# A change to a kernel

A Trainium2 kernel in raw Bass. Each change is traced through the code before it is run; then its result is given, and at the end why.

## The inputs

From the reference program:

~~~python
D_MODEL = 1024
BATCH = 1
SEQ = 1024
DEPTH = 1
GRID_W = 64
CTX_LEN = 256
HY_WIDTH = D_MODEL // 4
NA_HEAD_DIM = 64
NA_WIDTH = D_MODEL // 2
NA_HEADS = NA_WIDTH // NA_HEAD_DIM
LRU_WIDTH = D_MODEL // 4
LRU_BLOCKS = 4
MIX_WIDTH = HY_WIDTH + NA_WIDTH + LRU_WIDTH
IN_WIDTH = 3 * HY_WIDTH + 3 * NA_WIDTH + 2 * LRU_WIDTH
HY_ORDER = 2
HY_SHORT_CONV = 3
HY_BANDS = 16
HY_EMB = 2 * HY_BANDS + 1
HY_FILTER_HIDDEN = 64
HY_FAST_DECAY = 0.3
HY_SLOW_DECAY = 1.5
HY_DECAY_TARGET = 1e-2
NA_WIN_ROWS = 8
NA_WIN_COLS = 16
NA_COL_BLOCK = 16
NA_KEY_COLS = 32
LRU_CONV = 4
LRU_C = 8.0
D_FF = -(-8 * D_MODEL // (3 * 256)) * 256
RMS_EPS = 1e-6
NEG_INF = -1e30
kernel_name = 'hybrid_hyena_natten_rglru_diffusion_block'
~~~

The reference program's inputs, by name, type and shape:

~~~text
x: float32 [1, 1024, 1024]
c: float32 [1, 1024]
ctx: float32 [1, 256, 1024]
c_ctx: float32 [1024]
ada_w: float32 [1, 1024, 6144]
ada_b: float32 [1, 6144]
g_mix_pre: float32 [1, 1024]
g_mix_post: float32 [1, 1024]
g_ffn_pre: float32 [1, 1024]
g_ffn_post: float32 [1, 1024]
w_in: float32 [1, 1024, 2816]
w_out: float32 [1, 1024, 1024]
hy_conv_w: float32 [1, 3, 768]
hy_conv_b: float32 [1, 768]
hy_f_w1: float32 [1, 33, 64]
hy_f_b1: float32 [1, 64]
hy_f_w2: float32 [1, 64, 64]
hy_f_b2: float32 [1, 64]
hy_f_w3: float32 [1, 64, 1024]
hy_f_freq: float32 [1, 2, 64]
hy_bias: float32 [1, 2, 256]
na_rpb: float32 [1, 8, 15, 31]
lru_conv_w: float32 [1, 4, 256]
lru_conv_b: float32 [1, 256]
lru_wa: float32 [1, 2, 4, 64, 64]
lru_ba: float32 [1, 2, 256]
lru_wi: float32 [1, 2, 4, 64, 64]
lru_bi: float32 [1, 2, 256]
lru_lam: float32 [1, 2, 256]
ffn_w_gu: float32 [1, 1024, 5632]
ffn_w_down: float32 [1, 2816, 1024]
~~~

## The kernel

This version passes the check below. Parts that the changes do not touch are left out, as marked.

~~~python
import math
from contextlib import ExitStack
import numpy as np
import concourse.bass as bass
from concourse import mybir
F32 = mybir.dt.float32
F32R = mybir.dt.float32r
ALU = mybir.AluOpType
ACT = mybir.ActivationFunctionType
AX = mybir.AxisListType.X
ds = bass.ds
P = 128
D = 1024
SEQ = 1024
CTX = 256
# ... lines 16 to 25 left out
ALL = CTX + SEQ
# ... lines 27 to 33 left out
RAD = 8
# ... lines 35 to 52 left out
HALVES = ((CTX, CTX + HALF), (CTX + HALF, ALL))
# ... lines 54 to 56 left out
    for fi in range(2, len(FEATS)):
# ... lines 58 to 60 left out
FIRST = [min(j for j, job in enumerate(JOBS) if job[0] == fi) for fi in range(len(FEATS))]
LAST = [max(j for j, job in enumerate(JOBS) if job[0] == fi) for fi in range(len(FEATS))]
GATES_AFTER = {7: 0, 8: 1, 11: 2, 13: 3}
PAIRS = ((0, 4), (2, 6), (1, 5), (3, 7))
FORWARD_AT = {23: (0, 0), 24: (0, 1), 38: (1, 0), 39: (1, 1)}
INVERSE_AT = {35: (0, 0), 36: (0, 1), 50: (1, 0), 51: (1, 1)}
# ... lines 67 to 69 left out
def host_tables():
    t = np.arange(SEQ)
    g = np.arange(P)
    ktab = np.zeros((P, 6, RAD, P))
    for m in range(2):
        f, s = (g, -1.0) if m == 0 else (255 - g, 1.0)
        for i, (r, j) in enumerate(TAPS):
# ... lines 77 to 85 left out
    th = np.stack([np.pi * (((8 * a[:, None] + b) * (2 * a[None, :] + 1)) % 4096) / 2048 for b in range(RAD)])
# ... lines 87 to 109 left out
    return {
        "ktab": np.ascontiguousarray(ktab.reshape(P, 6 * SEQ).astype(np.float32)),
        "selc": np.ascontiguousarray(selc.astype(np.float32)),
        "ftab": np.ascontiguousarray(ftab.reshape(P, RAD * 2 * P).astype(np.float32)),
        "itab": np.ascontiguousarray(itab.reshape(P, RAD * 2 * P).astype(np.float32)), "zfeat": np.ascontiguousarray(z),
# ... lines 115 to 126 left out
def blocks():
    out = []
    for kind, (rb, cols, local_first) in enumerate(TABLES):
# ... lines 130 to 137 left out
LAST_USE = [max(i for i, b in enumerate(BLOCKS_Q) if b[2] == kind) for kind in range(6)]
def program(nc, A, out):
    ctx = ExitStack()
    with ctx:
        base = 16512
        def at(name, off, shape, dt=F32):
            return nc.alloc_sbuf_tensor_at(name, [P] + list(shape), dt, offset=base + off)
        def sem(name):
            return ctx.enter_context(nc.semaphore(name))
        P_HY, P_Q, P_KV, P_XG, H_, S_, SM = 24576, 49152, 65536, 116736, 124928, 157696, 206848
# ... lines 148 to 151 left out
        p_hy = at("p_hy", P_HY, [6, SEQ])
        p_q = at("p_q", P_Q, [4, SEQ])
        p_kv = at("p_kv", P_KV, [10, ALL])
# ... lines 155 to 157 left out
        ha_hi = at("ha_hi", H_, [KT, ALL], F32R)
        ha_lo = at("ha_lo", H_ + 40960, [KT, ALL], F32R)
        xm = at("xm", H_ + 40960, [KT, ALL])
        eo = at("eo", P_HY, [RAD, 2, 2 * HY])
        eo_lo = at("eo_lo", P_HY, [RAD, 2, 2 * HY], F32R)
        eo_hi = at("eo_hi", 57344, [RAD, 2, 2 * HY], F32R)
# ... lines 164 to 169 left out
        kmax = [at(f"kmax{r}", H_ + a, [2 * HY]) for r, a in enumerate((22528, 24576, 8192, 30720))]
        hb_row = [at("hb_row0", H_ + 8192, [2 * HY], F32R), at("hb_row1", H_ + 3072, [2 * HY], F32R)]
        one_row = at("one_row", H_ + 18432, [P], F32R)
        kabs = [at("kabs0", H_, [2, 2 * HY]), at("kabs1", H_ + 4096, [2, 2 * HY])]
        arow = at("arow", H_ + 26624, [2, HALF])
        zf = at("zf", H_, [SEQ])
        farg = at("farg", H_ + 4096, [HALF])
        fturn = at("fturn", H_ + 6144, [HALF])
        h1 = at("h1", H_ + 8192, [HALF])
        h2f = at("h2f", H_ + 10240, [HALF])
        w3s = at("w3s", H_ + 12288, [2, 2, HY])
        w3eo = at("w3eo", H_ + 16384, [2, 2, HY])
        w12 = at("w12", H_ + 20480, [2, 64])
        rowsA = at("rowsA", H_ + 20992, [P])
        rowsB = at("rowsB", H_ + 21504, [P])
        rowsC = at("rowsC", H_ + 22016, [P])
        hrow = at("hrow", 122880, [2 * HY])
        dec = at("dec", S_ + 40960, [KT, HY])
        xin = [at(f"xin{r}", a, [D]) for r, a in enumerate((90112, 94208, 98304, 102400, 114688, 118784))]
        late_tiles = [at("late0", H_ + 30720, [2, ALL]), at("late1", H_ + 71680, [2, ALL])]
        def xin_all(n):
            return late_tiles[n - 8][:, :, 6 * P:10 * P] if n >= 8 else xin[n % 6][:].rearrange("p (a c) -> p a c", a=2)
        def xin_cols(n, k):
            return xin_all(n)[:, k // 4, (k % 4) * P:(k % 4 + 1) * P]
        xstat = [at(f"xstat{r}", a, [D]) for r, a in enumerate((S_ + 32768, S_ + 36864, H_ + 12288))]
        V_ = P_KV + 20480
        l_u = [at("l_u0", V_, [ALL]), at("l_u1", V_ + 5120, [ALL])]
        l_r = [at("l_r0", P_KV, [ALL]), at("l_r1", V_ + 10240, [ALL])]
        l_i = [at("l_i0", P_KV + 5120, [ALL]), at("l_i1", V_ + 15360, [ALL])]
        l_a = [at("l_a0", P_KV + 10240, [ALL]), at("l_a1", P_Q, [ALL])]
# ... lines 200 to 205 stand in the diff
        tabs = at("tabs", XR_ + 2048, [4, 2, P])
        kf0 = [at("kf0", V_, [6, 2, HY]), at("kf0b", XR_ + 6144, [2, 2, HY])]
        kf1 = at("kf1", P_Q, [RAD, 2, HY])
        mix_hy = at("mix_hy", P_HY, [2, SEQ])
        kh = [at("kh0", 0, [ALL], F32R), at("kh1", H_, [ALL], F32R)]
        kl = [at("kl0", 5120, [ALL], F32R), at("kl1", H_ + 5120, [ALL], F32R)]
        qh = [at("qh0", H_ + 18432, [8, P], F32R), at("qh1", H_ + 10240, [8, P], F32R)]
        ql = [at("ql0", H_ + 22528, [8, P], F32R), at("ql1", H_ + 14336, [8, P], F32R)]
        gt = [at("gt0", 17920, [2, 16, 32]), at("gt1", H_ + 26624, [2, 16, 32])]
        mask = at("mask", 10240, [6 * KROWS * 32 - 4 * KROWS * 8])
        arow1 = at("arow1", H_ + 30720, [2, P])
        tb = [at("tb0", S_ + 36864, [T_COLS]), at("tb1", V_, [T_COLS])]
        vtm = at("vtm", S_, [4, 18, P])
        ada1 = at("ada1x", V_ + 10752, [2, D])
        pr = at("pr", P_KV + 40960, [2, 2, 640])
        pT = at("pT", P_HY + 8192, [2, 2, 5, P])
        zpad = at("zpad", H_ + 26624, [BIAS_R * BIAS_C])
        x1h = [at("x1a", S_, [KT, HALF]), at("x1b", S_ + 16384, [KT, HALF])]
        yo = [at("yo0", H_, [KT, HALF]), at("yo1", P_KV + 16384, [KT, HALF])]
        hm_hi = [at(f"hm_hi{k}", P_KV + 2048 * k, [HALF], F32R) for k in range(KT)]
        hm_lo = [at(f"hm_lo{k}", 81920 + 2048 * k if k < 2 else H_ + 14336 + 2048 * k, [HALF], F32R) for k in range(KT)]
        xr2 = [at("xr2", P_HY + 8192, [4, D]), at("xr3", P_HY + 24576, [4, D])]
        yd = at("yd", S_ + 32768, [4, D])
        hb3_hi = at("hb3_hi", S_ + 32768, [KT, HALF], F32R)
        hb3_lo = at("hb3_lo", P_KV + 32768, [KT, HALF], F32R)
        ysq = at("ysq", S_ + 16384, [HALF])
        yacc = at("yacc", S_ + 18432, [HALF])
        x1sq = at("x1sq", H_ + 16384, [KT, HALF])
        grow = at("grow", S_ + 4096, [D])
        x1t0 = [at("x1t0", S_ + 8192, [2, D]), at("x1t1", H_ + 8192, [2, D])]
        a_hi = at("a_hi", P_HY, [FT, HALF], F32R)
        a_lo = at("a_lo", P_HY + 45056, [FT, HALF], F32R)
        F0 = P_HY + 90112
        wl_hi = [at(f"wl_hi{n}", P_HY + 4096 * n, [D], F32R) for n in range(LATE)]
        wl_lo = [at(f"wl_lo{n}", P_HY + 45056 + 4096 * n, [D], F32R) for n in range(LATE)]
# ... lines 241 to 243 left out
        u0 = at("u0", P_HY, [KT, HALF])
        u1 = at("u1", S_ + 32768, [KT, HALF])
        sq1 = at("sq1", P_KV, [KT, HALF])
        T_OFF = (40960, 57344, 73728, 24576, 90112)
        t_hi = [at(f"t_hi{r}", a, [4, HALF], F32R) for r, a in enumerate(T_OFF)]
        t_lo = [at(f"t_lo{r}", a + 8192, [4, HALF], F32R) for r, a in enumerate(T_OFF)]
# ... lines 250 to 304 left out
        ps = ctx.enter_context(nc.psum_tensor("ps", [P, 8, 512], F32))
# ... lines 306 to 309 left out
        id_ld, colc_ps, ada_mm, arow_ok, k_e, nrow_ok, k_max = [sem(n) for n in ("id_ld", "colc_ps", "ada_mm", "arow_ok", "k_e", "nrow_ok", "k_max")]
# ... lines 311 to 313 left out
        spec = nc.dram_tensor("spec", (2, RAD, P, 2, HY), F32, kind="Internal").ap()
        lraw_ld = [sem("lraw_ld0"), sem("lraw_ld1")]
        lfree = [sem("lfree0"), sem("lfree1")]
        lhi, llo, ljob, x_r, k_bias, e_lod, v_ed = [sem(n) for n in ("lhi", "llo", "ljob", "x_r", "k_bias", "e_lod", "v_ed")]
        kraw_ld = [sem("kraw_ld0"), sem("kraw_ld1")]
        khi, klo, kjob, kv_rd, kv_ok, k_acc, e_hi, e_lo, x_lod = [
            sem(n) for n in ("khi", "klo", "kjob", "kv_rd", "kv_ok", "k_acc", "e_hi", "e_lo", "x_lod")]
        f1_ps, f1_cp, f1_ev, p_ok, v_ok, i2_ps, tab_ld = [sem(n) for n in ("f1_ps", "f1_cp", "f1_ev", "p_ok", "v_ok", "i2_ps", "tab_ld")]
        kspec_ld = [sem("kspec_ld0"), sem("kspec_ld1")]
        par_ld, flt_ld, dec_ld = sem("par_ld"), sem("flt_ld"), sem("dec_ld")
        x_ld = [sem(f"x_ld{r}") for r in range(6)]
        xs_ld = [sem(f"xs_ld{r}") for r in range(3)]
        dchain = sem("dchain")
        achain = sem("achain")
        cols_ps, cols_ok = sem("cols_ps"), sem("cols_ok")
        silt_ok, sil_ok, silp_ok = sem("silt_ok"), sem("sil_ok"), sem("silp_ok")
        f_ps, f_arg, f_sin = sem("f_ps"), sem("f_arg"), sem("f_sin")
        k_ps, k_abs, k_eo, k_fix, kc_ok = [sem(n) for n in ("k_ps", "k_abs", "k_eo", "k_fix", "kc_ok")]
        amix_ok = sem("amix_ok")
        x_sq, x_rs, x_sqrt, x_n, x_tp, x_mod, x_hi, x_lo = [sem("x_" + n) for n in ("sq", "rs", "sqrt", "n", "tp", "mod", "hi", "lo")]
        lw_ld, l_conv, l_gp, l_gate, l_dve, l_act, l_done, lam_a, lam_d = [
            sem(n) for n in ("lw_ld", "l_conv", "l_gp", "l_gate", "l_dve", "l_act", "l_done", "lam_a", "lam_d")]
        c_ok, c_tp, c_ev, z_ok, z_tp, z_ev = [sem(n) for n in ("c_ok", "c_tp", "c_ev", "z_ok", "z_tp", "z_ev")]
        mask_ld, rz_ok, rz_ld, rp_ld, rs_ld, v_tp, v_ev, kl_ok, t_ok, qk_done, mx_ok, exp_ok, t_done, pt_a, pv_done, ot_free, modp, tz_ok = [
            sem(n) for n in ("mask_ld", "rz_ok", "rz_ld", "rp_ld", "rs_ld", "v_tp", "v_ev", "kl_ok", "t_ok", "qk_done",
                             "mx_ok", "exp_ok", "t_done", "pt_a", "pv_done", "ot_free", "modp", "tz_ok")]
        g_ld = [sem("g_ld0"), sem("g_ld1")]
        rpad = nc.dram_tensor("rpad", (HEADS, BIAS_R, BIAS_C), F32, kind="Internal").ap()
        rskew = nc.dram_tensor("rskew", (HEADS, 16, BIAS_R, 32), F32, kind="Internal").ap()
        m_ld, n_sum, y_sq = sem("m_ld"), sem("n_sum"), sem("y_sq")
        m_hi, m_lo, xr_ld, t_ev, n_sq, n_ps, n_var, n_sqrt, n_tp, n_x1, n_h, n_hh, n_hl, t_tp = [
            sem(n) for n in ("m_hi", "m_lo", "xr_ld", "t_ev", "n_sq", "n_ps", "n_var", "n_sqrt",
# ... lines 346 to 351 stand in the diff
        pc_ld, PC_LD0 = g_ld, 256
        a_out, A_OUT0 = lraw_ld, 176
        a0_ld, A0_LD0 = kraw_ld, 48
        a1_ld, A1_LD0 = x_ld[2:], 16
        p1_out, P1_OUT0 = ks_out, 256
        cg_out, CG_OUT0 = ada_ld, 256
        p1_ps, P1_PS0 = ljob, 54
        p1_ev, P1_EV0 = lhi, 22
        c_eva, C_EVA0 = kv_rd, 12
        u_ok, U_OK0 = kv_ok, 8
        t_sum, T_SUM0 = k_eo, 16
        th_ok, TH_OK0 = x_hi, 24
        tl_ok, TL_OK0 = x_mod, 24
        x1_out, X1_OUT0 = par_ld, 272
        x1_ld, X1_LD0 = flt_ld, 32
        s_ok, S_OK0 = v_ed, 12
        wh_ok, WH_OK0 = khi, 6
        wl_ok, WL_OK0 = klo, 6
        prod, PROD0 = kjob, 16
        m_ev, M_EV0 = c_ok, 6
        gate_ok, GATE_OK0 = c_ev, 6
        a_ok, A_OK0 = tz_ok, 2
        a0_hi, A0_HI0 = e_hi, 8
        a0_lo, A0_LO0 = e_lod, 3
        a1_hi, A1_HI0 = l_gate, 24
        a1_lo, A1_LO0 = x_lod, 8
        y0_ps, Y0_PS0 = i2_ps, 8
        y0_d, Y0_D0 = l_done, 4
# ... lines 380 to 400 left out
        def first_rows(o):
            first, second = (0, 8) if o else (24, 32)
            lists = {}
            for i, (x, y) in enumerate(PAIRS):
# ... lines 405 to 408 left out
        HS = [slice(0, HALF), slice(HALF, SEQ)]
# ... lines 410 to 412 left out
        def lat_pieces(j):
# ... lines 414 to 426 left out
            lat = p_kv[:, t, CTX:ALL].rearrange("p (g c r) -> p g r c", c=GRID_W, r=4)
# ... lines 428 to 443 left out
        def mixed_channels(c):
            return (mix_hy[:, c, :].rearrange("p (a b) -> p b a", b=RAD),
# ... lines 446 to 457 left out
        def _(sp):
# ... lines 459 to 512 left out
            def spectrum_store(n, second):
                m, ri = n // 2, PART[n]
                sp.wait_ge(kv_ok, 2 * n + 1 + (second if n % 2 == 0 else not second))
                for side, j in enumerate((SECOND_TILES if second else FIRST_TILES)[m]):
# ... lines 517 to 522 left out
            sp.wait_ge(k_eo, 2 * RAD)
# ... lines 524 to 549 left out
            for g, name in enumerate(("lru_wa", "lru_wi")):
                for d in range(2):
                    for c in range(2):
                        for e in range(2):
                            sp.dma_start(l_w[64 * e:64 * e + 64, g * 4 + d * 2 + c, :], A[name][0, d, 2 * c + e]).then_inc(lw_ld, 16)
# ... lines 555 to 563 left out
            sp.wait_ge(l_conv, 2)
            def fft_tables(n):
                o, part = n // 4, n % 4
                src = A["ftab" if part < 2 else "itab"]
                sp.dma_start(tabs[:].rearrange("p b r n -> p (b r n)"), src[:, (part % 2) * 8 * P:(part % 2 + 1) * 8 * P]).then_inc(tab_ld, 16)
            def fft_filter(o):
                for j in range(RAD):
# ... lines 571 to 577 left out
            for j in range(FIRST[10], len(JOBS)):
# ... lines 579 to 581 left out
                if j in FORWARD_AT:
                    o, part = FORWARD_AT[j]
                    sp.wait_ge(f1_ps, 4 * o + 2 * part + 2)
                    fft_tables(4 * o + part + 1)
                if j in INVERSE_AT and j != max(INVERSE_AT):
                    o, part = INVERSE_AT[j]
                    sp.wait_ge(i2_ps, 4 * o + 2 * part + 2)
                    fft_tables(4 * o + part + 3)
                    if part:
# ... lines 591 to 750 left out
        def _(act):
            def split(J, half, b):
# ... lines 753 to 755 left out
                act.activation(w_hi[:, b, :], raw[:, b, :], ACT.Copy).then_inc(hi_done, 1)
# ... lines 757 to 788 left out
            def k_head(n):
# ... lines 790 to 792 left out
                act.activation(w_hi[:, n % 2, :], raw[:, n % 2, :], ACT.Copy).then_inc(khi, 1)
# ... lines 794 to 796 left out
            def filter_head(k):
                act.activation(eo_hi[:, k].rearrange("p x c -> p (x c)"), eo[:, k].rearrange("p x c -> p (x c)"), ACT.Copy).then_inc(e_hi, 1)
            def magnitudes(t):
# ... lines 800 to 803 left out
                if t >= 2:
                    act.wait_ge(k_max, t - 1)
                act.activation(kabs[t % 2][:], eo[:, TILE[t]], ACT.Abs).then_inc(k_abs, 1)
            for t in range(RAD // 2):
                magnitudes(t)
                filter_head(TILE[t])
            for t in range(RAD // 2, RAD, 2):
# ... lines 811 to 815 left out
            def mod_rows(ch):
# ... lines 817 to 821 left out
                act.activation(arow[:, ch % 2, :], ps[:, 6 - 2 * (ch % 2), :], ACT.Copy).then_inc(arow_ok, 1)
            def head_of(J):
                split(J, J // 2, J % 2)
            def normalise(n):
# ... lines 826 to 829 left out
                act.activation(xin_all(n), xin_all(n), ACT.Copy, scale=rx[:, n:n + 1]).then_inc(x_n, 1)
            def input_heads(G, half):
                a, z = TURNS[G]
                for k in range(4 * half, 4 * half + 4):
                    act.wait_ge(x_mod, KT * G + k + 1)
                    act.activation(ha_hi[:, k, a * P:z * P], xm[:, k, a * P:z * P], ACT.Copy).then_inc(x_hi, 1)
            def spectrum_copy(n):
# ... lines 837 to 839 left out
                act.activation(ktmp[:], ps[:, 0, :], ACT.Copy).then_inc(kc_ok, 1)
# ... lines 841 to 877 left out
            def lat_split(fi):
# ... lines 879 to 884 left out
                act.activation(w_hi[:, b, :], raw[:, b, :], ACT.Copy).then_inc(lhi, 1)
            def lat_out(j):
                act.wait_ge(ljob, j + 1)
                pieces = lat_pieces(j)
                for i, (dst, src, scale) in enumerate(pieces):
                    ins = act.activation(dst, src, ACT.Copy, scale=scale)
                ins.then_inc(lfree[j % 2], 1)
            PARTS = ((0, 256), (256, 512), (768, 512))
            def lru_gates(q):
# ... lines 894 to 898 left out
                for g, dst in ((0, l_r[b]), (1, l_i[b])):
                    for part, (o0, w) in enumerate(PARTS):
                        act.wait_ge(l_gp, (q * 2 + g) * 3 + part + 1)
                        act.activation(dst[:, o0:o0 + w], ps[:, 2 + g * 3 + part, 0:w], ACT.Tanh, scale=0.5,
# ... lines 903 to 915 left out
            def channels_in(c):
                act.wait_ge(c_tp, c + 1)
                act.activation(p_hy[:, c, :], ps[:, 4 + 2 * (c % 2):6 + 2 * (c % 2), :].rearrange("p a n -> p (a n)"),
                               ACT.Copy).then_inc(c_ev, 1)
            def second_in(o, i):
                act.wait_ge(f1_ps, 4 * o + (4 if o and i == 2 else i + 1))
                act.activation(rows(first_rows(o)[PAIRS[i][1]]), ps[:, 3 + (2 * i) % 6, :].rearrange("p (r c) -> p r c", r=2),
                               ACT.Copy).then_inc(f1_cp, 1)
            lat_split(0)
            input_heads(2, 0)
            lat_split(1)
            input_heads(2, 1)
            for r in range(2):
                act.wait_ge(ks_out[r], 256)
            def by_block(ap, rb):
                return ap[:, rb * HALF:(rb + 1) * HALF].rearrange("p (r b c) -> p b r c", b=4, c=16)
            def key_heads(hp):
                b = hp % 2
                if hp >= 2:
                    act.wait_ge(qk_done, 8 * (hp - 1))
                act.activation(kh[b][:], p_kv[:, hp, :], ACT.Copy).then_inc(kh_ok, 1)
                for rb in range(2):
                    ins = act.activation(qh[b][:, 4 * rb:4 * rb + 4].rearrange("p b (r c) -> p b r c", c=16), by_block(p_q[:, hp, :], rb), ACT.Copy)
                ins.then_inc(kh_ok, 1)
            for j in range(len(JOBS)):
                fi = JOBS[j][0]
                for c in TURN_AT.get(j, ()):
                    channels_in(c)
                if j in FORWARD_AT:
# ... lines 945 to 950 stand in the diff
                    lat_split(fi + 1)
                if j == 7:
                    lru_gates(0)
                if j == 9:
                    lru_gates(1)
                if j % 2 or j >= ACT_ONLY:
                    if j == FIRST[14]:
                        act.wait_ge(p_ok, 1)
                    if j == FIRST[16]:
                        act.wait_ge(c_tp, 6)
                    if j == FIRST[18]:
                        act.wait_ge(p_ok, 2)
                    if j == len(JOBS) - 1:
                        act.wait_ge(ljob, len(JOBS))
                        for r in range(2):
                            act.wait_ge(lfree[r], 26)
                        key_heads(0)
                    lat_out(j)
                if j == 7:
                    lru_decay(0, 0)
                if j == 9:
                    lru_decay(1, 2)
                if j == 10:
                    lru_gelu(0)
                if j == 11:
                    lru_gates(2)
                    lru_decay(2, 5)
                if j == 13:
# ... lines 979 to 984 left out
            def mix_head(k):
                if 2 <= k < 6:
                    act.wait_ge(ot_free, 8 * (k - 1))
                act.activation(hm_hi[k][:], mix_src(k, 0), ACT.Copy).then_inc(m_hi, 1)
            for g in VALUES_ACT:
                act.wait_ge(v_tp, g + 1)
                dst, src = value_tiles(g)
                act.activation(dst, src, ACT.Copy).then_inc(v_ev, 1)
            for n in range(33):
                if n < 32:
                    kind = BLOCKS_Q[n % 8][2]
                    L = BLOCKS_Q[n % 8][3] + CTX
                    for e in range(2):
# ... lines 998 to 1000 left out
                        if n == e == 0:
                            act.wait_ge(z_tp, 1)
                            dst, src = mixed_channels(0)
                            act.activation(dst, src, ACT.Copy).then_inc(z_ev, 1)
                if n >= 1:
# ... lines 1006 to 1009 left out
                    for e in range(2):
                        act.activation(pT[:, u % 2, e, 0:4, :], ps[:, 4 + e, :].rearrange("p (a b) -> p a b", b=P), ACT.Copy)
                    act.activation(arow1[:, u % 2, :], ps[:, 6, 256:384], ACT.Copy)
                    act.activation(pT[:, u % 2, :, 4, :], ps[:, 6, 0:256].rearrange("p (a b) -> p a b", b=P), ACT.Copy).then_inc(pt_a, 1)
# ... lines 1014 to 1023 left out
            def mix_heads(h, hi):
                for k in range(KT):
                    act.activation(hi[:, k, :], mix_src(k, h), ACT.Copy).then_inc(m_hi, 1)
            def evac_out(j):
# ... lines 1028 to 1030 left out
                act.activation(yo[j // 8][:, j % 8, :], ps[:, j % 2, :], ACT.Copy).then_inc(acc_free, 1)
# ... lines 1032 to 1060 left out
            def first_copy(f):
# ... lines 1062 to 1068 left out
                act.activation(st1[:, f % 2, :], ps[:, f % 2, :], ACT.Copy).then_inc(p1_ev, 1)
            def input_sums(j):
                for r in (0, 1, 2, 3):
                    act.wait_ge(t_sum, T_SUM0 + 4 * j + r + 1)
                    act.activation(t_hi[r][:, j, :], tsum[:, j % 2, r, :], ACT.Copy).then_inc(th_ok, 1)
                act.wait_ge(u_ok, U_OK0 + KT)
                act.activation(t_hi[4][:, j, :], u1[:, 4 + j, :], ACT.Identity, bias=mod[:, 28 + j, 0:1]).then_inc(th_ok, 1)
            def pair_head(u, r):
# ... lines 1077 to 1087 left out
                act.activation(whi[r][:], src, ACT.Copy).then_inc(wh_ok, 1)
# ... lines 1089 to 1099 left out
            def act0_head(i):
# ... lines 1101 to 1103 left out
                act.activation(a0h[:, i % 2, :], a0f[:, i % 2, :], ACT.Copy).then_inc(a0_hi, 1)
            def act1_head(i):
# ... lines 1106 to 1108 left out
                act.activation(a_hi[:, i, :], a1f[:, i % 4, :], ACT.Copy).then_inc(a1_hi, 1)
            def turned(n):
# ... lines 1111 to 1113 left out
                if kind == "a":
                    act.activation(raw[:, q % 2, :], src, ACT.Copy).then_inc(t_ev, 1)
                elif kind == "b":
                    act.activation(x1h[1][:, :, q * P:(q + 1) * P], src.rearrange("p (k n) -> p k n", n=P), ACT.Copy).then_inc(t_ev, 1)
                else:
                    for r in range(2):
                        act.wait_ge(cg_out[r], CG_OUT0 + 16 * FT // 2)
                    act.activation(grow[:], src, ACT.Copy).then_inc(t_ev, 1)
# ... lines 1122 to 1154 left out
            for q in (1, 3):
# ... lines 1156 to 1159 left out
                act.activation(yd[:, q, :], ps[:, 2 * q:2 * q + 2, :].rearrange("p a b -> p (a b)"), ACT.Copy).then_inc(y0_a, 1)
# ... lines 1161 to 1168 left out
            def late_head(i):
                J, n, b = J_DN + i, i - (2 * FT - LATE), i % 2
                act.wait_ge(job_done, J_D2 + 2 * n + 2)
                if n >= 2:
                    act.wait_ge(a0_ld[b], A0_LD0 + 16 * (FT // 2 + 1))
                    act.activation(wl_hi[n][:], raw3[:, b, :], ACT.Copy).then_inc(a0_hi, 1)
                else:
                    act.wait_ge(raw_ld[b], 16 * (J // 2) + 16)
                    act.activation(wl_hi[n][:], raw[:, b, :], ACT.Copy).then_inc(hi_done, 1)
# ... lines 1178 to 1199 left out
        def _(pool):
# ... lines 1201 to 1220 left out
                pool.wait_ge(khi, n + 1)
                if n >= 2:
                    pool.wait_ge(kjob, TABLE_DONE[n - 2])
                pool.tensor_tensor(w_lo[:, n % 2, :], raw[:, n % 2, :], w_hi[:, n % 2, :].bitcast(F32), ALU.subtract).then_inc(klo, 1)
            def input_rests(G, half):
                a, z = TURNS[G]
                for k in RESTS_POOL[G]:
                    k += 4 * half
                    pool.wait_ge(x_hi, KT * G + k + 1)
                    pool.tensor_tensor(ha_lo[:, k, a * P:z * P], xm[:, k, a * P:z * P], ha_hi[:, k, a * P:z * P].bitcast(F32),
                                       ALU.subtract).then_inc(x_lo, 1)
            k_rest(0)
            for n, k in enumerate(TILE):
                if n not in DVE_SPLIT:
                    pool.wait_ge(k_abs, n + 1)
                    pool.wait_ge(e_hi, n + 1)
                    pool.tensor_tensor(eo_lo[:, k].rearrange("p x c -> p (x c)"), eo[:, k].rearrange("p x c -> p (x c)"),
                                       eo_hi[:, k].bitcast(F32).rearrange("p x c -> p (x c)"), ALU.subtract).then_inc(e_lo, 1)
            k_rest(1)
            k_rest(2)
            k_rest(3)
            k_rest(4)
            input_rests(0, 0)
            k_rest(5)
            input_rests(0, 1)
            input_rests(1, 0)
            input_rests(1, 1)
            lat_rest(0)
# ... lines 1249 to 1256 stand in the diff
                for a in range(0, ALL, ALL // 4):
                    part = slice(a, a + ALL // 4)
                    pool.tensor_tensor(kl[b][:, part], p_kv[:, hp, part], kh[b][:, part].bitcast(F32), ALU.subtract)
                pool.wait_ge(kh_ok, 2 * hp + 2)
                for rb in range(2):
                    ins = pool.tensor_tensor(ql[b][:, 4 * rb:4 * rb + 4].rearrange("p b (r c) -> p b r c", c=16),
                                             p_q[:, hp, rb * HALF:(rb + 1) * HALF].rearrange("p (r b c) -> p b r c", b=4, c=16),
                                             qh[b][:, 4 * rb:4 * rb + 4].bitcast(F32).rearrange("p b (r c) -> p b r c", c=16), ALU.subtract)
                ins.then_inc(kl_ok, 1)
            def bias_table(hp, kind):
                rb, cols, _ = TABLES[kind]
                w = KIND_COLS[cols][1]
                off = sum(KROWS * KIND_COLS[TABLES[j][1]][1] for j in range(kind))
                m0, k0 = 4 - 4 * rb, (8, 0, 0)[cols]
                for e in range(2):
                    if hp == kind == 0 and e == 1:
                        pool.wait_ge(v_tp, 18)
                    pool.tensor_tensor(tb[e][:, T_AT[kind]:T_AT[kind] + KROWS * w].rearrange("p (g k r) -> p g k r", k=w, r=4),
                                       gt[hp % 2][:, e, m0:m0 + KROWS, k0:k0 + w].rearrange("p (g r) k -> p g k r", r=4),
                                       mask[:, off:off + KROWS * w].rearrange("p (g k r) -> p g k r", k=w, r=4), ALU.add).then_inc(t_ok, 1)
            pool.wait_ge(ljob, len(JOBS))
            key_rests(0)
            pool.wait_ge(mask_ld, 16)
            for hp in range(4):
                pool.wait_ge(g_ld[hp % 2], 128 * (hp // 2 + 1))
                for kind in range(6):
                    if hp:
                        pool.wait_ge(mx_ok, 2 * (8 * (hp - 1) + LAST_USE[kind] + 1))
# ... lines 1285 to 1293 left out
            for i, k in enumerate(EARLY):
# ... lines 1295 to 1327 left out
        def _(dve):
# ... lines 1329 to 1352 left out
            def filter_layer(layer):
# ... lines 1354 to 1358 left out
                for part in (TWO_PI_HEAD, TWO_PI_REST):
                    link(dve.scalar_tensor_tensor(farg[:], fturn[:], -part, farg[:], ALU.mult, ALU.add))
# ... lines 1361 to 1363 left out
            for x, op in enumerate((ALU.add, ALU.subtract)):
# ... lines 1365 to 1372 left out
            def larger(t):
                dve.wait_ge(k_abs, t + 1)
                if t >= 4:
                    dve.wait_ge(k_acc, t - 3)
                dve.tensor_tensor(kmax[t % 4][:], kabs[t % 2][:, 0], kabs[t % 2][:, 1], ALU.max).then_inc(k_max, 1)
# ... lines 1378 to 1406 left out
            for p in range(1, RAD // 2):
# ... lines 1408 to 1420 left out
            dve.wait_ge(k_eo, 4 * RAD // 2)
            link(dve.tensor_copy(one_row[0:1, :], ones[0:1, :]))
            dve.wait_ge(k_acc, RAD)
            dve.tensor_copy(kmax[0][:], ps[:, 5, :]).then_inc(k_max, 1)
            dve.wait_ge(k_acc, RAD + 1)
# ... lines 1426 to 1430 left out
            def lam_series():
# ... lines 1432 to 1513 left out
            modulate_rests(0, 1)
            modulate(1, 0)
            even_classes(3)
            modulate_rests(1, 0)
            modulate(1, 1)
            modulate_rests(1, 1)
            other_class(3)
            same_class(3)
            modulate(2, 0)
            modulate_rests(2, 0)
            modulate(2, 1)
            modulate_rests(2, 1)
            for r in range(2):
                dve.wait_ge(ks_out[r], 256)
            def lat_out(j):
                dve.wait_ge(ljob, j + 1)
                for dst, src, scale in lat_pieces(j):
                    ins = dve.tensor_scalar(dst, src, scale, None, ALU.mult)
                ins.then_inc(lfree[0], 1)
            def lru_conv(c):
                if c == 0:
                    dve.wait_ge(x_lo, 16)
                dve.wait_ge(lfree[c], 3)
                xr, u = p_kv[:, 8 + c, :], l_u[c]
                w = lambda k: colB[:, 24 + 2 * k + c:25 + 2 * k + c]
                link(dve.tensor_scalar(u[:], xr, w(2), colB[:, 32 + c:33 + c], ALU.mult, ALU.add))
                for k, sh in ((0, -2), (1, -1), (3, 1)):
                    for a, z in ((0, CTX), (CTX, ALL)):
                        lo, hi = (a - sh, z) if sh < 0 else (a, z - sh)
# ... lines 1543 to 1548 stand in the diff
                xg = p_xg[:, c, :]
                link(dve.tensor_tensor(l_q[:], xg, xg, ALU.mult))
                link(dve.tensor_scalar(l_q[:], l_q[:], 0.044715, 1.0, ALU.mult, ALU.add))
                link(dve.tensor_tensor(l_q[:], l_q[:], xg, ALU.mult))
                dve.nop().then_inc(l_dve, 1)
            def lru_input(q, acts):
                c, b = q // 2, q % 2
                dve.wait_ge(l_act, acts)
                link(dve.scalar_tensor_tensor(l_i[b][:], l_i[b][:], 1.0, l_u[c][:], ALU.add, ALU.mult))
                link(dve.scalar_tensor_tensor(l_i[b][:], l_a[b][:], 1.0, l_i[b][:], ALU.add, ALU.mult))
                link(dve.tensor_tensor(l_i[b][:], l_i[b][:], l_r[b][:], ALU.mult))
            def lru_forward(q):
                link(dve.tensor_tensor_scan(l_h[:], l_a[0][:], l_i[0][:], 0.0, ALU.mult, ALU.add))
                dve.nop().then_inc(l_done, 1)
            def lru_backward(q):
                a, i, h = l_a[1], l_i[1], l_r[1]
                link(dve.tensor_tensor_scan(h[:, 0:CTX][:, ::-1], a[:, 0:CTX][:, ::-1], i[:, 0:CTX][:, ::-1], 0.0, ALU.mult, ALU.add))
                link(dve.tensor_tensor_scan(h[:, CTX:ALL][:, ::-1], a[:, CTX:ALL][:, ::-1], i[:, CTX:ALL][:, ::-1],
                                            h[:, 0:1], ALU.mult, ALU.add))
            def lru_join(q, acts):
                xg, hsum = p_xg[:, q // 2, :], l_a[1][:, 0:SEQ]
                link(dve.tensor_tensor(hsum, l_h[:, CTX:ALL], l_r[1][:, CTX:ALL], ALU.add))
                dve.wait_ge(l_act, acts)
                link(dve.scalar_tensor_tensor(l_q[:], l_q[:], 1.0, xg, ALU.add, ALU.mult))
                link(dve.scalar_tensor_tensor(xg, l_q[:], 0.5, hsum, ALU.mult, ALU.mult))
                dve.nop().then_inc(l_done, 1)
            def short_conv(c):
                dve.wait_ge(lfree[1], 6 + c)
# ... lines 1577 to 1590 left out
            def first_stage(o, lists):
                for part in range(2):
                    for op in (ALU.add, ALU.subtract):
                        for i in (2 * part, 2 * part + 1):
# ... lines 1595 to 1603 left out
            def later_stages(x, free, sign, signal=None):
# ... lines 1605 to 1636 left out
                for n, (out, r, c, base) in enumerate(((y1, rp, RSQ2, u0), (y7, rq, RSQ2, v0), (y5, rp, -RSQ2, u0), (y3, rq, -RSQ2, v0))):
# ... lines 1638 to 1645 left out
            def by_filter(o, w, free):
# ... lines 1647 to 1661 left out
                dve.wait_ge(kspec_ld[o], 16 * RAD)
                products(0)
                for j in range(RAD):
                    cross(j)
                    if j + 1 < RAD:
# ... lines 1667 to 1676 left out
                dve.tensor_tensor(w_lo[:, fi % 2, :], raw[:, fi % 2, :], w_hi[:, fi % 2, :].bitcast(F32), ALU.subtract).then_inc(llo, 1)
            def halves(x, free):
                s = [free[0], free[1], free[2], x[0]]
                for half in range(2):
                    for i in (2 * half, 2 * half + 1):
                        both(s[i], x[PAIRS[i][0]], x[PAIRS[i][1]], ALU.add)
                    for i in (2 * half, 2 * half + 1):
                        both(x[PAIRS[i][1]], x[PAIRS[i][0]], x[PAIRS[i][1]], ALU.subtract)
                out = list(x)
                for i in range(4):
                    out[PAIRS[i][0]] = s[i]
                return out, (x[PAIRS[1][0]], x[PAIRS[2][0]], x[PAIRS[3][0]])
            def convolve(o):
                lists = first_rows(o)
                first_stage(o, lists)
                w, free = later_stages(lists, ((80, 81), (86, 87), (88, 89)) if o else ((80, 81), (0, 1), (2, 3)), -1)
                if RESTS_DVE[o:o + 1]:
                    lat_rest(RESTS_DVE[o])
                by_filter(o, w, free)
                y, free = halves(w, free)
                V_ROWS[o], _ = later_stages(y, free, 1, v_ok)
            def gate(o):
                if o:
                    dve.wait_ge(c_ev, 6)
                else:
                    dve.wait_ge(c_ev, 4)
                x = p_hy[:, 2 + 2 * o:4 + 2 * o, :]
                for i, (q, _) in enumerate(PAIRS):
# ... lines 1705 to 1711 stand in the diff
                     16: lambda: (lru_input(2, 7), lru_forward(2)),
                     18: lambda: (lru_input(3, 9), lru_backward(3), lru_join(3, 10)),
                     }
            for j in range(ACT_ONLY):
                if j % 2 == 0:
                    lat_out(j)
                if j in after:
                    after[j]()
            for c in range(4):
                short_conv(c)
            convolve(0)
            short_conv(4)
            gate(0)
            short_conv(5)
            convolve(1)
            gate(1)
            def zero_blocks(e):
                for z in T_ZERO:
                    ins = dve.memset(tb[e][:, z:z + CTX], 0.0)
                ins.then_inc(tz_ok, 1)
            dve.wait_ge(ljob, len(JOBS))
            zero_blocks(0)
            for g in VALUES_DVE:
                dve.wait_ge(v_tp, g + 1)
                dst, src = value_tiles(g)
                dve.tensor_copy(dst, src).then_inc(v_ed, 1)
            zero_blocks(1)
            dve.wait_ge(tz_ok, 2)
# ... lines 1740 to 1973 left out
        def _(pe):
            def product(J, b, dst, rhs, nk=KT, start=True, stop=True, between=None, ready=None, order=None):
                pe.wait_ge(hi_done, J + 1)
                for i_, k in enumerate(order or range(nk)):
                    if ready:
                        ready(k)
                    for n, x in enumerate(rhs(k)):
# ... lines 1981 to 1995 left out
            for j in range(2):
                jj = slice(64 * j, 64 * j + 64)
# ... lines 1998 to 2002 left out
            def taps(p, x):
                if p:
                    pe.wait_ge(k_eo, 4 * p - 2 + 2 * x)
                for e in range(2):
                    r, j = TAPS[2 * p + e]
                    jj = slice(64 * j, 64 * j + 64)
# ... lines 2009 to 2011 left out
            def filter_norm(t):
                pe.wait_ge(k_max, t + 1)
                g = slice(32 * (t % 4), 32 * (t % 4) + 32)
                pe.matmul(ps[g, 5, :], ones[:, 0:32], kmax[t % 4][:], start=t < 4, stop=t >= 4).then_inc(k_acc, 1)
            def join_norm():
                pe.wait_ge(k_max, RAD + 1)
                pe.matmul(ps[0:1, 5, :], ones[:, 0:1], kmax[0][:], start=True, stop=True).then_inc(k_acc, 1)
            def tap_products(n, parts, w, taps_, first=False, last=False):
                for i in parts:
                    t = TABLE[n] if i < RAD else ODD_TABLE[n]
                    c = i if i < RAD else i - RAD + 4 * (n % 2)
# ... lines 2023 to 2025 left out
            def first_spectrum():
                pe.wait_ge(khi, 1)
                for i in range(RAD):
                    pe.wait_ge(e_hi, i + 1)
                    tap_products(0, (i,), w_hi, eo_hi, first=True)
                for t in range(RAD // 2, RAD):
                    filter_norm(t)
                pe.wait_ge(klo, 1)
                tap_products(0, range(RAD), w_lo, eo_hi)
                join_norm()
                for i in range(RAD):
# ... lines 2037 to 2101 left out
            for p in range(RAD // 2):
# ... lines 2103 to 2105 left out
            for t in range(RAD // 2):
# ... lines 2107 to 2109 left out
            pe.wait_ge(k_eo, 2 * RAD)
# ... lines 2111 to 2126 left out
            turn_input(1, 0)
            even_products(3)
            turn_input(1, 1)
            other_products(3)
            same_products(3)
            turn_input(2, 0)
            def lat_job(j, between=None):
                fi, a, z = JOBS[j]
                b = fi % 2
                dst = ps[:, j % 2, 0:z - a]
                if j >= 2:
                    pe.wait_ge(lfree[j % 2], j // 2)
                elif j:
                    pe.wait_ge(kv_rd, 10)
                else:
                    pe.wait_ge(kc_ok, 4)
                if j < 6:
                    pe.wait_ge(x_lo, 12 if z <= 6 * P else 16)
                    pe.wait_ge(x_lod, 4 if z <= 6 * P else 8)
                pe.wait_ge(lhi, fi + 1)
                for k in range(KT):
                    for n, x in enumerate((ha_hi, ha_lo)):
                        pe.matmul(dst, w_hi[:, b, k * P:(k + 1) * P], x[:, k, a:z], start=k == 0 and n == 0, stop=False)
                if between:
                    between()
                pe.wait_ge(llo, fi + 1)
                for k in range(KT):
                    ins = pe.matmul(dst, w_lo[:, b, k * P:(k + 1) * P], ha_hi[:, k, a:z], start=False, stop=k == KT - 1)
# ... lines 2155 to 2169 stand in the diff
                if c == 2:
                    pe.wait_ge(f1_ev, 3)
                if c == 4:
                    pe.wait_ge(f1_ev, 7)
                for t in range(RAD):
                    bank = 4 + 2 * (c % 2) + t // 4
                    ins = pe.transpose(ps[:, bank, (t % 4) * P:(t % 4 + 1) * P], conv[:, c % 2, t::RAD], ident[:])
                ins.then_inc(c_tp, 1)
            def forward(o, part):
                pe.wait_ge(tab_ld, 16 * (4 * o + part + 1))
                for i in (2 * part, 2 * part + 1):
                    if i == 0:
                        if o:
                            pe.wait_ge(z_ok, 4)
                        else:
                            pe.wait_ge(c_ev, 2)
                    if i == 3:
                        pe.wait_ge(f1_ev, 4 * o + 1)
                    for e, b in enumerate(PAIRS[i]):
                        for r in range(2):
                            ins = pe.matmul(ps[:, 2 + (2 * i) % 6 + e, r * HY:(r + 1) * HY], tabs[:, 2 * (i % 2) + e, r, :],
                                            p_hy[:, 2 * o:2 * o + 2, b * P:(b + 1) * P], start=True, stop=True)
                    ins.then_inc(f1_ps, 1)
            def inverse(o, part, v):
                pe.wait_ge(tab_ld, 16 * (4 * o + part + 3))
                pe.wait_ge(c_ev, 6 if o else 4)
                for i in (2 * part, 2 * part + 1):
                    pe.wait_ge(v_ok, 3 * o + min(i, 2) + 1)
                    for e, b in enumerate(PAIRS[i]):
# ... lines 2199 to 2202 left out
            for j in range(len(JOBS)):
# ... lines 2204 to 2211 left out
                if j in INVERSE_AT:
                    o, part = INVERSE_AT[j]
                    inverse(o, part, V_ROWS[o])
# ... lines 2215 to 2219 left out
                if j in GATES_AFTER:
                    if j == 7:
                        pe.wait_ge(lw_ld, 256)
                    lru_gates(GATES_AFTER[j])
            def scores(n):
# ... lines 2225 to 2231 left out
                for i, (q_, k_) in enumerate(((qh[b], kh[b]), (qh[b], kl[b]), (ql[b], kh[b]))):
                    for part in range(2):
                        for e in range(2):
                            hh = slice(64 * e, 64 * e + 64)
                            if part == 0:
# ... lines 2237 to 2265 left out
            for c in range(2):
                for t in range(RAD):
                    ins = pe.transpose(ps[:, 4 + 2 * c + t // 4, (t % 4) * P:(t % 4 + 1) * P], p_hy[:, 4 + c, t * P:(t + 1) * P], ident[:])
                ins.then_inc(z_tp, 1)
            def turn(u):
# ... lines 2271 to 2275 left out
                for e in range(2):
                    pe.wait_ge(nrm_ok, 2 * u + e + 1)
                    for c, (a, m) in enumerate(chunks[0:4]):
# ... lines 2279 to 2288 left out
            def values(v):
# ... lines 2290 to 2294 left out
                for c in range(5):
                    m = L // 3 if c < 3 else P
                    tile = 4 * (rb + c) + cb if c < 3 else 13 + c
                    for e in range(2):
                        hh = slice(64 * e, 64 * e + 64)
# ... lines 2300 to 2456 left out
            def tokens(i, x, q):
                qs = slice(q * P, (q + 1) * P)
# ... lines 2459 to 2534 left out
~~~

## The check

Each version is built for the chip and then run in the instruction-level simulator with its race detector on. The run must end, and the outputs must be finite and agree with the reference within bounds. A version can fail by a data race, a semaphore race, a deadlock, NaN or inf, wrong values, a read of memory that it has not written, or a refusal by the build. The simulator fills memory that was never written with NaN and refuses most reads of bytes that still belong to an earlier tile.

## Change 1, to the kernel above

~~~diff
--- before.py
+++ after.py
@@ -200,6 +200,10 @@
         l_h = at("l_h", P_Q + 5120, [ALL])
         l_q = at("l_q", P_Q + 10240, [SEQ])
         l_w = at("l_w", P_Q + 14336, [8, 64])
+        u_hi = at("u_hi", P_HY + 12288, [ALL], F32R)
+        u_lo = at("u_lo", P_HY + 17408, [ALL], F32R)
+        lw_hi = at("lw_hi", P_KV + 15360, [8, P], F32R)
+        lw_lo = at("lw_lo", P_HY + 8192, [8, P], F32R)
         conv = at("conv", 98304, [2, SEQ])
         XR_ = P_KV + 40960
         fx = at("fx", P_HY, [90, HY])
@@ -346,6 +350,8 @@
                              "n_tp", "n_x1", "n_h", "n_hh", "n_hl", "t_tp")]
         xp_ld = [sem("xp_ld0"), sem("xp_ld1")]
         xt_out = [sem("xt_out0"), sem("xt_out1")]
+        lu_hi, LU_HI0 = k_max, RAD + 1
+        lu_lo, LU_LO0 = k_acc, RAD + 1
         n_rc, N_RC0 = f1_ps, 8
         n_rb, N_RB0 = f1_cp, 8
         raw2_ld, RAW2_LD0 = kspec_ld, 128
@@ -945,6 +951,20 @@
                     o, part = FORWARD_AT[j]
                     second_in(o, 2 * part)
                     second_in(o, 2 * part + 1)
+                if j == 3:
+                    act.wait_ge(lw_ld, 256)
+                    act.wait_ge(lu_lo, LU_LO0 + 1)
+                    for e in range(2):
+                        ee = slice(64 * e, 64 * e + 64)
+                        ins = act.activation(lw_hi[ee, :, ee], l_w[ee], ACT.Copy)
+                    ins.then_inc(lu_hi, 1)
+                if j == 6:
+                    act.wait_ge(l_conv, 1)
+                    act.activation(u_hi[:], l_u[0][:], ACT.Copy).then_inc(lu_hi, 1)
+                if j == 10:
+                    act.wait_ge(l_conv, 2)
+                    act.wait_ge(l_gp, 12)
+                    act.activation(u_hi[:], l_u[1][:], ACT.Copy).then_inc(lu_hi, 1)
                 if j == 5:
                     lat_split(2)
                 elif 6 <= j != FIRST[6] and j == FIRST[fi] and fi + 1 < len(FEATS):
@@ -1249,8 +1269,17 @@
             input_rests(2, 0)
             lat_rest(1)
             input_rests(2, 1)
+            def recurrence_rest(n):
+                pool.wait_ge(lu_hi, LU_HI0 + n + 2)
+                pool.wait_ge(lu_lo, LU_LO0 + n + 2)
+                pool.tensor_tensor(u_lo[:], l_u[n][:], u_hi[:].bitcast(F32), ALU.subtract).then_inc(lu_lo, 1)
+            for w in (lw_hi, lw_lo):
+                ins = pool.memset(w[:].bitcast(F32), 0.0)
+            ins.then_inc(lu_lo, 1)
             for fi in range(2, len(FEATS)):
                 lat_rest(fi)
+                if fi in (3, 5):
+                    recurrence_rest((fi - 3) // 2)
             def key_rests(hp):
                 b = hp % 2
                 pool.wait_ge(kh_ok, 2 * hp + 1)
@@ -1543,6 +1572,12 @@
                         ins = dve.scalar_tensor_tensor(u[:, lo:hi], xr[:, lo + sh:hi + sh], w(k), u[:, lo:hi], ALU.mult, ALU.add)
                     link(ins)
                 dve.nop().then_inc(l_conv, 1)
+            def gate_rests():
+                dve.wait_ge(lu_hi, LU_HI0 + 1)
+                for e in range(2):
+                    ee = slice(64 * e, 64 * e + 64)
+                    ins = dve.tensor_tensor(lw_lo[ee, :, ee], l_w[ee], lw_hi[ee, :, ee].bitcast(F32), ALU.subtract)
+                ins.then_inc(lu_lo, 1)
             def lru_inner(c):
                 dve.wait_ge(lfree[0], 4 + c)
                 dve.wait_ge(lfree[1], 4 + c)
@@ -1705,7 +1740,7 @@
                     dve.wait_ge(i2_ps, 4 * o + i + 1)
                     dve.tensor_tensor(z_view(x, q), ps[:, 4 + q, :].rearrange("p (h c n) -> p h c n", h=2, n=P),
                                       z_view(x, q), ALU.mult).then_inc(z_ok, 1)
-            after = {2: lam_series, 4: lambda: lru_conv(0), 6: lambda: lru_conv(1),
+            after = {2: lam_series, 4: lambda: (lru_conv(0), gate_rests()), 6: lambda: lru_conv(1),
                      8: lambda: (lru_inner(0), lru_input(0, 2)), 10: lambda: lru_forward(0),
                      12: lambda: (lru_input(1, 4), lru_backward(1)),
                      14: lambda: (lru_join(1, 5), lru_inner(1)),
@@ -2155,15 +2190,15 @@
                 ins.then_inc(ljob, 1)
             def lru_gates(q):
                 c, d = q // 2, q % 2
-                pe.wait_ge(l_conv, c + 1)
+                pe.wait_ge(lu_hi, LU_HI0 + c + 2)
+                pe.wait_ge(lu_lo, LU_LO0 + c + 3)
                 for g in range(2):
                     for part, (o0, w_) in enumerate(((0, 256), (256, 512), (768, 512))):
                         if q:
                             pe.wait_ge(l_gate, (q - 1) * 6 + g * 3 + part + 1)
-                        for e in range(2):
-                            ee = slice(64 * e, 64 * e + 64)
-                            ins = pe.matmul(ps[ee, 2 + g * 3 + part, 0:w_], l_w[ee, g * 4 + d * 2 + c, :], l_u[c][ee, o0:o0 + w_],
-                                            start=True, stop=True)
+                        for n, (w, u) in enumerate(((lw_hi, u_hi), (lw_lo, u_hi), (lw_hi, u_lo))):
+                            ins = pe.matmul(ps[:, 2 + g * 3 + part, 0:w_], w[:, g * 4 + d * 2 + c, :], u[:, o0:o0 + w_],
+                                            start=n == 0, stop=n == 2)
                         ins.then_inc(l_gp, 1)
             def turn_channels(c):
                 pe.wait_ge(c_ok, c + 1)
~~~

### Trace

1. The diff, in order.
- Allocations: `u_hi` 36864–41984, `u_lo` 41984–47104, `lw_lo` 32768–36864, `lw_hi` 80896–84992, all F32R.
- `lu_hi` reuses `k_max` from 9; `lu_lo` reuses `k_acc` from 9.
- ACT: at j=3 it writes the diagonal blocks of `lw_hi`; at j=6 and j=10 it writes `u_hi`.
- Pool: it memsets `lw_hi` and `lw_lo`, and runs `recurrence_rest` after `lat_rest(3)` and `lat_rest(5)`.
- DVE: `gate_rests` follows `lru_conv(0)`.
- PE: `lru_gates` waits on the new counters and issues three 128-wide matmuls per part into banks 2–7.

2. Are the semaphore bases right? `filter_norm` runs for eight values of t and `join_norm` once, so `k_acc` ends at 9. `larger` gives eight increments of `k_max`, and the copy after `k_acc, RAD` gives the ninth. Both bases equal RAD+1 = 9. Among the printed aliases no other name takes either semaphore. Lines 380 to 400 are left out and cannot be checked.

3. Can different increments meet one `lu_lo` wait? Pool's memset gives 10, ACT waits for 10 before its copy, and `lu_hi` then reaches 10. DVE waits for that and raises `lu_lo` to 11. Pool waits for 11 and raises it to 12; the second rest waits for 12 and raises it to 13. PE waits for 12 at c=0 and 13 at c=1. Each increment follows the wait on its predecessor. `lu_hi` is raised by ACT alone (10, 11, 12), and the waits are DVE 10, Pool 11 and 12, PE 11 and 12. Both chains are strict.

4. Does the memset hit bytes still being read? `lw_lo` lies in `eo_lo` (24576–57344) and `lw_hi` in `eo_hi` (57344–90112). The last spectrum products stand before `turn_input(2, 0)` on PE. Pool reaches the memset after `lat_rest(1)`, whose head is `lat_split(1)` on ACT, issued after `input_heads(2, 0)`. That waits `x_mod` 17 and up, which comes from DVE working on PE's transposes. The Trainium skill's TensorE page says matmuls complete in program order, so the products have finished. The waits on `ks_out` in ACT and DVE raise a question about staging tiles that Pool does not wait for. The printed `eo` tiles fill both regions during the products, so such a tile should lie elsewhere; its allocation line is left out.

5. Which later writers reach the new tiles? Jobs 0–5 serve the two recurrence inputs, 6–9 the two `xg` features, and 10 onward the Hyena channels in pairs; this agrees with `lfree` counts 3, 4+c and 6+c. So `p_hy[:, 2]` at 32768 is written by jobs 14 and 15, and tiles 3, 4 and 5 by jobs 16 to 21. The last reader of all four new tiles is `lru_gates(3)`, after job 13. Output of job 14 waits `ljob` 15, which PE gives behind those gates. Tiles 0 and 1 end at 32768, exactly where `lw_lo` starts. `lw_hi` starts where `l_a0` ends (65536+15360) and ends below V_ at 86016. `p_kv[:, 3]` comes with the later key jobs. No overlap is live.

6. Is `u_hi` overwritten too early? ACT at j=10 waits `l_conv` 2 and `l_gp` 12. Each q gives 2×3 = 6 increments, so 12 means that gates 0 and 1 have finished with `u_hi` and `u_lo`. Pool's second `u_lo` write waits `lu_hi` 12, which follows that ACT copy. The reuse is ordered.

7. Does anything read unwritten bytes? All 128×8×128 words of both weight tiles are zeroed before the blocks land. ACT writes `lw_hi[ee, :, ee]`, [64, 8, 64] from `l_w[ee]`, for both halves; DVE writes the same blocks of `lw_lo`. Increments sit on the second of two instructions; ACT and DVE queues are FIFO by the PSUM page of the Trainium skill. For Pool, completion of the second memset joins all eight cores, and each core does its shares in order, so the first is covered too. `l_w` is complete at `lw_ld` 256 = 16 DMAs × 16.

8. Does the early part deadlock? ACT at j=3 needs `lw_ld` and Pool's memset, and the memset precedes `lat_rest(2)`. DVE after job 4 runs `lru_conv(0)` and then needs that ACT copy. ACT at j=6 needs `l_conv` 1, which DVE gives before `gate_rests`. PE job 5 needs `lfree[1]` 2, from ACT's outputs 1 and 3. The SP lines ahead of the `l_w` DMAs are left out; if they needed the third feature's head (ACT, j=5), ACT would hang at j=3. The printed lines show no such wait.

9. Middle trip: PE after job 7 needs `lu_lo` 12. Pool needs `lat_rest(3)`, headed by ACT's `lat_split(3)` at j=6, right after the new copy and with no wait on gate 0. ACT at j=7 then waits for `l_gp`, which PE can produce. PE job 8 and gate 1 follow. ACT at j=10 finds `l_gp` 12 without needing job 10 itself.

10. Last trips: Pool `lat_rest(4)` has its head from j=8, and `lat_rest(5)` from j=10 after the second `u_hi`. `recurrence_rest(1)` then gives 13, PE runs gate 2 after job 11, and gate 3 after job 13 reuses it. No cycle appears.

11. Are values and operands right? The block-diagonal stationary gives, on rows `ee`, `l_w[ee].T @ u[ee]`, since the other block is zero. The terms hi·hi, lo·hi and hi·lo are accumulated with `start=n == 0`, `stop=n == 2`; only a lo·lo term is dropped. Widths 256, 512 and 512 fit one 2 KiB bank. `l_gate` still orders bank reuse, and the old `l_conv` wait is implied by the ACT copy. Pool touches SBUF only. DVE's two inputs start in the same quadrant.

12. Is the `memset` through `bitcast(F32)` into a tile later read as F32R refused? Zero is the same in either form. The Trainium skill does not say whether a builder check traces the writer's dtype; no printed line shows a refusal.

13. Weighing: the riskiest new access is Pool's memset over the old `eo` regions, closed by the `x_mod`–`lat_split(1)` chain. The residue is the left-out SP order and aliases, and the bitcast memset. The forecast is a pass.

Verdict before the run: it passes the check (chance of passing: 75 in 100).

### Result

The version passed the check. It also gave the right result on a Trainium2 chip.

## Why change 1 passed

A near version failed with a data race:

~~~text
RaceCondition: Serialization hazard (Pool instruction with Q7 core 0 reading SBUF partitions 64-79 then Pool instruction with Q7 core 4 reading SBUF partitions 64-79): the earlier instruction is Pool instruction #40 and engine Pool is only synchronized with Pool instructions through #38 when the current instruction issues; two Q7 cores both reading, or both writing, the same 16 SBUF partitions at the same time can corrupt data and hang the Pool engine (seen on trn2 hardware). Make the Pool engine wait for the earlier instruction's completion before it issues the current one.
Earlier instruction:
[cut]
~~~

From that version to this one:

~~~diff
--- before.py
+++ after.py
@@ -1271,20 +1271,14 @@
             input_rests(2, 1)
             def recurrence_rest(n):
-                pool.wait_ge(lu_hi, LU_HI0 + n + 1)
-                if n:
-                    pool.tensor_tensor(u_lo[:], l_u[n - 1][:], u_hi[:].bitcast(F32), ALU.subtract).then_inc(lu_lo, 1)
-                    return
-                for e in range(2):
-                    ee = slice(64 * e, 64 * e + 64)
-                    ins = pool.tensor_tensor(lw_lo[ee, :, ee], l_w[ee], lw_hi[ee, :, ee].bitcast(F32), ALU.subtract)
-                ins.then_inc(lu_lo, 1)
+                pool.wait_ge(lu_hi, LU_HI0 + n + 2)
+                pool.wait_ge(lu_lo, LU_LO0 + n + 2)
+                pool.tensor_tensor(u_lo[:], l_u[n][:], u_hi[:].bitcast(F32), ALU.subtract).then_inc(lu_lo, 1)
             for w in (lw_hi, lw_lo):
                 ins = pool.memset(w[:].bitcast(F32), 0.0)
             ins.then_inc(lu_lo, 1)
-            recurrence_rest(0)
             for fi in range(2, len(FEATS)):
                 lat_rest(fi)
                 if fi in (3, 5):
-                    recurrence_rest((fi - 1) // 2)
+                    recurrence_rest((fi - 3) // 2)
             def key_rests(hp):
                 b = hp % 2
@@ -1579,4 +1573,10 @@
                     link(ins)
                 dve.nop().then_inc(l_conv, 1)
+            def gate_rests():
+                dve.wait_ge(lu_hi, LU_HI0 + 1)
+                for e in range(2):
+                    ee = slice(64 * e, 64 * e + 64)
+                    ins = dve.tensor_tensor(lw_lo[ee, :, ee], l_w[ee], lw_hi[ee, :, ee].bitcast(F32), ALU.subtract)
+                ins.then_inc(lu_lo, 1)
             def lru_inner(c):
                 dve.wait_ge(lfree[0], 4 + c)
@@ -1741,5 +1741,5 @@
                     dve.tensor_tensor(z_view(x, q), ps[:, 4 + q, :].rearrange("p (h c n) -> p h c n", h=2, n=P),
                                       z_view(x, q), ALU.mult).then_inc(z_ok, 1)
-            after = {2: lam_series, 4: lambda: lru_conv(0), 6: lambda: lru_conv(1),
+            after = {2: lam_series, 4: lambda: (lru_conv(0), gate_rests()), 6: lambda: lru_conv(1),
                      8: lambda: (lru_inner(0), lru_input(0, 2)), 10: lambda: lru_forward(0),
                      12: lambda: (lru_input(1, 4), lru_backward(1)),
~~~

The place most likely to break was the remainder of the gate weights. It works on partition halves, since `ee = slice(64 * e, 64 * e + 64)` starts at 0 and then at 64. In the near version Pool ran these two `tensor_tensor` instructions and went on to `lat_rest(2)`.

The deciding rule comes from the message: two Q7 cores must not both read, or both write, the same 16 partitions at once. Cores count from the operand's start partition. In the `e == 1` instruction, core 0 therefore reads partitions 64-79; in an instruction over all 128 partitions, core 4 reads them. The cut message does not name the pair in full. #40 fits the `e == 1` subtraction, the only Pool instruction printed in that diff that starts at partition 64; the later one is likely in `lat_rest(2)`, whose body is left out. Synchronization through #38 fits the second memset, which `lu_lo` and then `lu_hi` had ordered. The `lu_lo` increment on the `e == 1` subtraction was not waited for by Pool.

Here `gate_rests` issues both half-width subtractions on DVE, after `dve.wait_ge(lu_hi, LU_HI0 + 1)`. Pool's added instructions, the two memsets and the `u_lo` subtractions, all start at partition 0 and span 128, so each core keeps its own 16 partitions. `pool.wait_ge(lu_lo, LU_LO0 + n + 2)` keeps the 11th increment, now DVE's, ahead of Pool's 12th.

The trace in hindsight. The forecast was right. Steps 3 and 6 to 10 decided it, with the counter chains, the reuse of `u_hi` and the absence of a cycle. The recounted values hold: `lu_lo` 10 to 13, `lu_hi` 10 to 12, `l_gp` 12, PE waits 12 and 13. The trace missed the main risk: step 7 says, rightly, that each Pool core does its own shares in order, and step 11 checks only that Pool touches SBUF, but neither compares start partitions between neighbouring Pool instructions. Step 4 guessed at the staging tile, and steps 2 and 8 rested on left-out lines. The pass settles for this version the doubts about `memset` through `bitcast(F32)`, the SP order and the aliases.

To carry over. When a change gives Pool an instruction that starts at a partition other than 0, map its Q7 cores from that start and compare them with its Pool neighbours; where two different cores meet on the same 16 partitions, look for a wait on the earlier instruction's completion.
